# A change to a kernel

A Trainium2 kernel in Tile. Each change is traced through the code before it is run; then its result is given, and at the end why.

## The reference

~~~python
import numpy as np
def setup_inputs():
    batch, seq, dim = 32, 1024, 2048
    return {
        "grad_output": np.random.randn(batch, seq, dim).astype(np.float32),
    }
def reference(grad_output: np.ndarray) -> np.ndarray:
    return np.sum(grad_output, axis=(0, 1)).astype(np.float32)
import numpy as _np_drawn
_drawn = setup_inputs
def setup_inputs():
    _np_drawn.random.seed(23049383)
    return _drawn()
~~~

## The kernel

This version passes the check below.

~~~python
from contextlib import ExitStack
import concourse.bass as bass
import concourse.tile as tile
from concourse import bass_utils, mybir
from concourse._compat import with_exitstack
P = 128
SLOTS = 3
TILE = 8
TILES = 30
WIDE = 4
DIRECT = 13
LAST = (1, 1)
LOOPS = 9
LANES = 4
FILLER = 256
LEFT = ((0, 512, 1), (512, 512, 2), (1024, 512, 3))
RIGHT = ((1536, 256, 0), (1792, 256, 1))
@with_exitstack
def kernel_body(
    ctx: ExitStack,
    tc: tile.TileContext,
    grad_output: bass.AP,
    out: bass.AP,
):
    nc = tc.nc
    fp32 = mybir.dt.float32
    D = out.shape[-1]
    flat = grad_output.rearrange("b s d -> (b s) d")
    R = flat.shape[0]
    assert (1 + TILE * TILES + DIRECT + sum(LAST)) * P == R
    assert TILES == SLOTS * (LOOPS + 1) and (DIRECT - 1) % LANES == 0
    const_pool = ctx.enter_context(tc.tile_pool(name="const", bufs=1))
    psum_pool = ctx.enter_context(tc.tile_pool(name="psum", bufs=1, space=bass.MemoryType.PSUM))
    ring = const_pool.tile([P, SLOTS * TILE * D], fp32)
    head = const_pool.tile([P, D], fp32)
    ones = const_pool.tile([P, 1], fp32)
    warm = const_pool.tile([1, 1], fp32)
    res = head[0:1, :]
    psum = psum_pool.tile([P, 6 * 512], fp32)
    one, vec, end, used, mm, cp, done = (
        tc.alloc_semaphore(n) for n in ("one", "vec", "end", "used", "mm", "cp", "done")
    )
    head_in = tc.alloc_semaphore("head")
    slot_in = [tc.alloc_semaphore(f"slot{s}") for s in range(SLOTS)]
    row_in = [tc.alloc_semaphore(f"row{j}") for j in range(LANES + 1)]
    last_in = [tc.alloc_semaphore(f"last{i}") for i in range(2 * len(LAST))]
    def rows(at, m):
        return ring[:, at * D : (at + m) * D]
    at_row = 0
    loads = []
    def load(m, dst, lane, after=None, first=None, lo=0, hi=D):
        nonlocal at_row
        if first is None:
            first = at_row
            at_row += P * m
        src = flat[first : first + P * m].rearrange("(p m) d -> p m d", p=P)[:, :, lo:hi]
        loads.append((dst.rearrange("p (m d) -> p m d", m=m), src, lane, after))
    load(1, head[:], head_in)
    for k in range(TILES):
        s = k % SLOTS
        load(TILE, rows(s * TILE, TILE), slot_in[s], (vec, k - 2) if k >= SLOTS else None)
    load(1, rows(LANES, 1), row_in[LANES], (vec, TILES - 2))
    for i in range(DIRECT - 1):
        j = i % LANES
        load(1, rows(j, 1), row_in[j], (used, i - LANES + 1) if i >= LANES else (vec, TILES - 2))
    cut = RIGHT[0][0]
    final = []
    at = (SLOTS * TILE - WIDE) * D
    for lo, hi, pieces in ((0, cut, LEFT), (cut, D, RIGHT)):
        first = at_row
        for m in LAST:
            lane = last_in[len(final)]
            n = m * (hi - lo)
            load(m, ring[:, at : at + n], lane, (end, 1), first, lo, hi)
            final.append((at, m, lo, hi, pieces, lane))
            first += P * m
            at += n
    def issue(dst, src, lane, after):
        dma = nc.sync.dma_start(out=dst, in_=src)
        if after is not None:
            dma._wait_ge(*after)
        dma.then_inc(lane, 16)
    section = tc.tile_critical(no_gpsimd_drain=True)
    section.__enter__()
    for x in loads:
        issue(*x)
    nc.gpsimd.memset(ones[:], 1.0).then_inc(one, 1)
    def take(engine, lane):
        engine.wait_ge(lane, 16).then_inc(lane, -16)
    def vadd(at, other, n):
        return nc.vector.tensor_add(out=rows(at, n), in0=rows(at, n), in1=other)
    def settle():
        nc.vector.drain(fusable=False)
    def fold(at, n):
        return vadd(at, rows(at + n, n), n)
    def tile_sum(s):
        at, before = s * TILE, (s - 1) % SLOTS * TILE
        take(nc.vector, slot_in[s])
        settle()
        vadd(at, rows(before, WIDE), WIDE).then_inc(vec, 1)
        settle()
        return fold(at, WIDE)
    take(nc.vector, slot_in[0])
    fold(0, WIDE)
    nc.vector.wait_ge(head_in, 16)
    settle()
    vadd(0, head[:], 1)
    with nc.vector.Fori(0, LOOPS):
        for s in (1, 2, 0):
            tile_sum(s)
    tile_sum(1)
    tile_sum(2).then_inc(end, 1)
    at = (SLOTS - 1) * TILE
    settle()
    fold(at, 2)
    settle()
    fold(at, 1).then_inc(end, 1)
    sums = {}
    for b, (lo, n, g) in enumerate(LEFT + RIGHT):
        sums[lo] = psum[32 * g : 32 * g + 1, 512 * b : 512 * b + n]
    ready = {}
    def add(at, pieces, base=0, wait=None, used=None, start=False, stop=False):
        for lo, n, g in pieces:
            x = at + lo - base
            mat = nc.tensor.matmul(sums[lo], lhsT=ones[:], rhs=ring[:, x : x + n], start=start, stop=stop)
            if wait is not None:
                mat._wait_ge(*wait)
                wait = None
            if stop:
                mat.then_inc(mm, 1)
                ready[lo] = len(ready) + 1
        if used is not None:
            mat.then_inc(used, 1)
    nc.tensor.wait_ge(one, 1)
    add(LANES * D, LEFT + RIGHT, wait=(row_in[LANES], 16), start=True)
    with nc.tensor.Fori(0, (DIRECT - 1) // LANES):
        for j in range(LANES):
            take(nc.tensor, row_in[j])
            if FILLER:
                nc.tensor.matmul(
                    psum[0:1, 5 * 512 : 5 * 512 + FILLER], lhsT=ones[:], rhs=ring[:, j * D : j * D + FILLER], start=True, stop=True
                )
            add(j * D, LEFT + RIGHT, used=used)
    add((SLOTS - 1) * TILE * D, LEFT + RIGHT, wait=(end, 2))
    for f, (at, m, lo, hi, pieces, lane) in enumerate(final):
        for j in range(m):
            stop = f % len(LAST) == len(LAST) - 1 and j == m - 1
            add(at + j * (hi - lo), pieces, lo, wait=None if j else (lane, 16), stop=stop)
    nc.scalar.copy(out=warm[:], in_=ones[0:1, :])._wait_ge(one, 1)
    for k, (lo, n, g) in enumerate(LEFT + RIGHT):
        copy = nc.vector.tensor_copy if k % 2 else nc.scalar.copy
        copy(out=res[:, lo : lo + n], in_=sums[lo])._wait_ge(mm, ready[lo]).then_inc(cp, 1)
    nc.sync.dma_start(out=out[None, :], in_=res)._wait_ge(cp, len(ready)).then_inc(done, 16)
    section.__exit__(None, None, None)
    with tc.tile_critical(no_gpsimd_drain=True):
        nc.sync.wait_ge(done, 16)
_INS = ['grad_output']
_OUTS = [((2048,), 'float32')]
def kernel(**inputs):
    import numpy as _np
    import concourse.bacc as _bacc
    import concourse.tile as _tile
    from concourse import mybir as _mybir
    from concourse.bass_utils import run_bass_kernel_spmd as _run
    nc = _bacc.Bacc("TRN2", target_bir_lowering=False, num_devices=1)
    arrays, args = {}, []
    for name in _INS:
        a = _np.ascontiguousarray(inputs[name])
        if a.dtype.kind in "iu":
            a = a.astype(_np.int64)
        arrays[f"in_{name}_dram"] = a
        args.append(nc.dram_tensor(f"in_{name}_dram", a.shape, _mybir.dt.from_np(a.dtype), kind="ExternalInput").ap())
    for i, (shape, dtype) in enumerate(_OUTS):
        dt = _mybir.dt.from_np(_np.dtype(dtype))
        args.append(nc.dram_tensor(f"out_{i}_dram", shape, dt, kind="ExternalOutput").ap())
    with _tile.TileContext(nc) as tc:
        kernel_body(tc, *args)
    r = _run(nc, [arrays], core_ids=[0])
    got = tuple(r.results[0][f"out_{i}_dram"] for i in range(len(_OUTS)))
    return got[0]
~~~

## The check

Each version is built for the chip and then run in the instruction-level simulator with its race detector on. The run must end, and the outputs must be finite and agree with the reference within bounds. A version can fail by a data race, a semaphore race, a deadlock, NaN or inf, wrong values, a read of memory that it has not written, or a refusal by the build. The simulator fills memory that was never written with NaN and refuses most reads of bytes that still belong to an earlier tile. Tile gives a tile its slot at its first write; tiles of one tag take their slots in the order in which the code first writes them, while other ready work may be reordered; a deadlock over slots is found when the kernel is built.

## Change 1, to the kernel above

~~~diff
--- before.py
+++ after.py
@@ -6,15 +6,16 @@
 P = 128
 SLOTS = 3
 TILE = 8
+FIRST = 4
 TILES = 30
 WIDE = 4
-DIRECT = 13
-LAST = (1, 1)
+SINGLES = 9
+LAST = 2
 LOOPS = 9
 LANES = 4
 FILLER = 256
-LEFT = ((0, 512, 1), (512, 512, 2), (1024, 512, 3))
-RIGHT = ((1536, 256, 0), (1792, 256, 1))
+LEFT = ((0, 512, 0), (512, 512, 1), (1024, 512, 2))
+RIGHT = ((1536, 256, 2), (1792, 256, 3))
 @with_exitstack
 def kernel_body(
     ctx: ExitStack,
@@ -27,23 +28,21 @@
     D = out.shape[-1]
     flat = grad_output.rearrange("b s d -> (b s) d")
     R = flat.shape[0]
-    assert (1 + TILE * TILES + DIRECT + sum(LAST)) * P == R
-    assert TILES == SLOTS * (LOOPS + 1) and (DIRECT - 1) % LANES == 0
+    assert (1 + FIRST + TILE * TILES + SINGLES + LAST) * P == R
+    assert TILES == SLOTS * (LOOPS + 1) and SINGLES % LANES == 1
     const_pool = ctx.enter_context(tc.tile_pool(name="const", bufs=1))
     psum_pool = ctx.enter_context(tc.tile_pool(name="psum", bufs=1, space=bass.MemoryType.PSUM))
     ring = const_pool.tile([P, SLOTS * TILE * D], fp32)
     head = const_pool.tile([P, D], fp32)
     ones = const_pool.tile([P, 1], fp32)
     warm = const_pool.tile([1, 1], fp32)
-    res = head[0:1, :]
-    psum = psum_pool.tile([P, 6 * 512], fp32)
-    one, vec, end, used, mm, cp, done = (
-        tc.alloc_semaphore(n) for n in ("one", "vec", "end", "used", "mm", "cp", "done")
-    )
-    head_in = tc.alloc_semaphore("head")
+    psum = psum_pool.tile([P, 3 * 512], fp32)
+    names = ("one", "zero", "vec", "step", "used", "mm", "cp", "done")
+    one, zero, vec, step, used, mm, cp, done = (tc.alloc_semaphore(n) for n in names)
     slot_in = [tc.alloc_semaphore(f"slot{s}") for s in range(SLOTS)]
     row_in = [tc.alloc_semaphore(f"row{j}") for j in range(LANES + 1)]
-    last_in = [tc.alloc_semaphore(f"last{i}") for i in range(2 * len(LAST))]
+    last_in = [tc.alloc_semaphore(f"last{i}") for i in range(2 * LAST)]
+    head_in = tc.alloc_semaphore("head")
     def rows(at, m):
         return ring[:, at * D : (at + m) * D]
     at_row = 0
@@ -56,70 +55,78 @@
         src = flat[first : first + P * m].rearrange("(p m) d -> p m d", p=P)[:, :, lo:hi]
         loads.append((dst.rearrange("p (m d) -> p m d", m=m), src, lane, after))
     load(1, head[:], head_in)
+    load(FIRST, rows(0, FIRST), slot_in[0])
     for k in range(TILES):
-        s = k % SLOTS
-        load(TILE, rows(s * TILE, TILE), slot_in[s], (vec, k - 2) if k >= SLOTS else None)
-    load(1, rows(LANES, 1), row_in[LANES], (vec, TILES - 2))
-    for i in range(DIRECT - 1):
-        j = i % LANES
-        load(1, rows(j, 1), row_in[j], (used, i - LANES + 1) if i >= LANES else (vec, TILES - 2))
+        s = (k + 1) % SLOTS
+        load(TILE, rows(s * TILE, TILE), slot_in[s], (vec, k - 1) if k > 1 else None)
+    free = (vec, TILES - 1)
+    at = TILE
+    single_at = [at + LANES] + [at + j for j in range(LANES)]
+    for i in range(SINGLES):
+        j = 0 if i == 0 else 1 + (i - 1) % LANES
+        load(1, rows(single_at[j], 1), row_in[j], (used, i - LANES) if i > LANES else free)
+    at = (TILE + LANES + 1) * D
+    final = []
     cut = RIGHT[0][0]
-    final = []
-    at = (SLOTS * TILE - WIDE) * D
     for lo, hi, pieces in ((0, cut, LEFT), (cut, D, RIGHT)):
-        first = at_row
-        for m in LAST:
+        for j in range(LAST):
+            n = hi - lo
             lane = last_in[len(final)]
-            n = m * (hi - lo)
-            load(m, ring[:, at : at + n], lane, (end, 1), first, lo, hi)
-            final.append((at, m, lo, hi, pieces, lane))
-            first += P * m
+            load(1, ring[:, at : at + n], lane, free, at_row + j * P, lo, hi)
+            final.append((at, lo, pieces, lane, j == LAST - 1))
             at += n
-    def issue(dst, src, lane, after):
+    section = tc.tile_critical(no_gpsimd_drain=True)
+    section.__enter__()
+    for dst, src, lane, after in loads:
         dma = nc.sync.dma_start(out=dst, in_=src)
         if after is not None:
             dma._wait_ge(*after)
         dma.then_inc(lane, 16)
-    section = tc.tile_critical(no_gpsimd_drain=True)
-    section.__enter__()
-    for x in loads:
-        issue(*x)
     nc.gpsimd.memset(ones[:], 1.0).then_inc(one, 1)
     def take(engine, lane):
         engine.wait_ge(lane, 16).then_inc(lane, -16)
+    def settle():
+        nc.vector.drain(fusable=False)
     def vadd(at, other, n):
         return nc.vector.tensor_add(out=rows(at, n), in0=rows(at, n), in1=other)
-    def settle():
-        nc.vector.drain(fusable=False)
-    def fold(at, n):
-        return vadd(at, rows(at + n, n), n)
-    def tile_sum(s):
-        at, before = s * TILE, (s - 1) % SLOTS * TILE
-        take(nc.vector, slot_in[s])
-        settle()
-        vadd(at, rows(before, WIDE), WIDE).then_inc(vec, 1)
-        settle()
-        return fold(at, WIDE)
+    nc.vector.memset(psum[:, : 2 * 512], 0.0).then_inc(zero, 1)
     take(nc.vector, slot_in[0])
-    fold(0, WIDE)
     nc.vector.wait_ge(head_in, 16)
-    settle()
     vadd(0, head[:], 1)
     with nc.vector.Fori(0, LOOPS):
         for s in (1, 2, 0):
-            tile_sum(s)
-    tile_sum(1)
-    tile_sum(2).then_inc(end, 1)
-    at = (SLOTS - 1) * TILE
+            at, before = s * TILE, (s - 1) % SLOTS * TILE
+            take(nc.vector, slot_in[s])
+            settle()
+            vadd(at, rows(before, WIDE), WIDE).then_inc(vec, 1)
+            settle()
+            vadd(at, rows(at + WIDE, WIDE), WIDE)
     settle()
-    fold(at, 2)
-    settle()
-    fold(at, 1).then_inc(end, 1)
+    n_vec, n_step = TILES - SLOTS, 0
+    height = WIDE
+    for s, to in ((1, 3), (2, 2), (0, 1)):
+        at, before = s * TILE, (s - 1) % SLOTS * TILE
+        take(nc.vector, slot_in[s])
+        add = vadd(at, rows(before, height), height).then_inc(vec, 1)
+        if n_step:
+            add._wait_ge(step, n_step)
+        n_vec += 1
+        after = (vec, n_vec)
+        height = TILE
+        while height > to:
+            n = min(height // 2, height - to)
+            height -= n
+            vadd(at, rows(at + height, n), n)._wait_ge(*after).then_inc(step, 1)
+            n_step += 1
+            after = (step, n_step)
+    summed = after
     sums = {}
-    for b, (lo, n, g) in enumerate(LEFT + RIGHT):
-        sums[lo] = psum[32 * g : 32 * g + 1, 512 * b : 512 * b + n]
-    ready = {}
-    def add(at, pieces, base=0, wait=None, used=None, start=False, stop=False):
+    for bank, pieces in enumerate((LEFT, RIGHT)):
+        for lo, n, g in pieces:
+            sums[lo] = psum[32 * g : 32 * g + 1, 512 * bank : 512 * bank + n]
+    n_mm = 0
+    def add(at, pieces, base=0, wait=None, start=False, stop=False):
+        nonlocal n_mm
         for lo, n, g in pieces:
             x = at + lo - base
             mat = nc.tensor.matmul(sums[lo], lhsT=ones[:], rhs=ring[:, x : x + n], start=start, stop=stop)
@@ -128,32 +135,39 @@
                 wait = None
             if stop:
                 mat.then_inc(mm, 1)
-                ready[lo] = len(ready) + 1
-        if used is not None:
-            mat.then_inc(used, 1)
+                n_mm += 1
+        return mat
     nc.tensor.wait_ge(one, 1)
-    add(LANES * D, LEFT + RIGHT, wait=(row_in[LANES], 16), start=True)
-    with nc.tensor.Fori(0, (DIRECT - 1) // LANES):
-        for j in range(LANES):
-            take(nc.tensor, row_in[j])
+    nc.tensor.wait_ge(zero, 1)
+    add(single_at[0] * D, LEFT + RIGHT, wait=(row_in[0], 16), start=True)
+    with nc.tensor.Fori(0, (SINGLES - 1) // LANES):
+        for at, lane in zip(single_at[1:], row_in[1:]):
+            take(nc.tensor, lane)
             if FILLER:
                 nc.tensor.matmul(
-                    psum[0:1, 5 * 512 : 5 * 512 + FILLER], lhsT=ones[:], rhs=ring[:, j * D : j * D + FILLER], start=True, stop=True
+                    psum[96:97, 2 * 512 : 2 * 512 + FILLER], lhsT=ones[:], rhs=rows(at, 1)[:, :FILLER], start=True, stop=True
                 )
-            add(j * D, LEFT + RIGHT, used=used)
-    add((SLOTS - 1) * TILE * D, LEFT + RIGHT, wait=(end, 2))
-    for f, (at, m, lo, hi, pieces, lane) in enumerate(final):
-        for j in range(m):
-            stop = f % len(LAST) == len(LAST) - 1 and j == m - 1
-            add(at + j * (hi - lo), pieces, lo, wait=None if j else (lane, 16), stop=stop)
+            add(at * D, LEFT + RIGHT).then_inc(used, 1)
+    add(0, LEFT + RIGHT, wait=summed)
+    for at, lo, pieces, lane, stop in final:
+        add(at, pieces, lo, wait=(lane, 16), stop=stop)
     nc.scalar.copy(out=warm[:], in_=ones[0:1, :])._wait_ge(one, 1)
-    for k, (lo, n, g) in enumerate(LEFT + RIGHT):
-        copy = nc.vector.tensor_copy if k % 2 else nc.scalar.copy
-        copy(out=res[:, lo : lo + n], in_=sums[lo])._wait_ge(mm, ready[lo]).then_inc(cp, 1)
-    nc.sync.dma_start(out=out[None, :], in_=res)._wait_ge(cp, len(ready)).then_inc(done, 16)
+    parts = []
+    at = 2 * TILE * D
+    for bank, (pieces, copy) in enumerate(((LEFT, nc.scalar.copy), (RIGHT, nc.vector.tensor_copy))):
+        n = pieces[0][1]
+        lo, hi = 32 * pieces[0][2], 32 * pieces[-1][2] + 32
+        ready = len(LEFT) if bank == 0 else n_mm
+        res = ring[lo:hi, at : at + n]
+        copy(out=res, in_=psum[lo:hi, 512 * bank : 512 * bank + n])._wait_ge(mm, ready).then_inc(cp, 1)
+        parts.append((pieces[0][0], n, len(pieces), ring[lo:hi:32, at : at + n]))
+        at += n
+    for i, (lo, n, g, res) in enumerate(parts):
+        dst = out[lo : lo + g * n].rearrange("(g n) -> g n", g=g)
+        nc.sync.dma_start(out=dst, in_=res)._wait_ge(cp, i + 1).then_inc(done, 16)
     section.__exit__(None, None, None)
     with tc.tile_critical(no_gpsimd_drain=True):
-        nc.sync.wait_ge(done, 16)
+        nc.sync.wait_ge(done, 32)
 _INS = ['grad_output']
 _OUTS = [((2048,), 'float32')]
 def kernel(**inputs):
~~~

### Trace

1. Diff inventory.
 - Constants: `FIRST = 4`, `SINGLES = 9`, `LAST = 2`; LEFT uses quadrants 0, 1, 2 and RIGHT uses 2, 3.
 - Allocation: `psum` is 3 banks; `res` in `head` is gone; semaphores `zero` and `step` are new, `end` is gone.
 - Loads: a four-row load goes to slot 0; tiles start in slot 1; singles go to rows 12 and 8..11; finals go from row 13.
 - Vector: a PSUM memset, the loop inlined, and a tail on `vec`/`step`.
 - Tensor: sums in banks 0 and 1, filler in bank 2, waits on `zero` and `summed`.
 - Output: one ACT copy, one Vector copy, two stores waiting on `cp` 1 and 2, `done` at 32.

2. Counts. 1 + 4 + 240 + 9 + 2 = 256, times 128 gives 32768, which is R. 30 = 3 × 10 and 9 % 4 = 1. Both asserts hold. SBUF does not grow, and PSUM shrinks from six banks to three.

3. Can a tile load overwrite a slot still in use? Load k goes to `(k + 1) % SLOTS` and waits `vec >= k - 1`.
 - k = 0 and 1 go to slots 1 and 2 with no wait.
 - k = 2 goes to slot 0 after vec 1. That is the add into slot 1 that reads rows 0..3, after the FIRST data was taken and settled.
 - k = 15 goes to slot 1 after vec 14. That add belongs to tile 13 and reads slot 1 as `before`; tile 12's fold was drained earlier.
 - k = 29 goes to slot 0 after vec 28, the add that reads slot 0.
 
 The subtraction on each `slot_in` precedes the add that releases its slot. This closes.

4. Does the head add order correctly? `take(nc.vector, slot_in[0])` and `wait_ge(head_in, 16)` precede `vadd(0, head[:], 1)`, and the first loop trip has `settle()` before it reads rows 0..3. It holds.

5. Tail by hand. The loop gives vec 27, then a drain.
 - s=1: rows 8..11 += 0..3 (vec 28); rows 8..11 += 12..15 after vec 28 (step 1); n = min(2, 1) = 1, so row 8 += row 11 after step 1 (step 2). Height is 3.
 - s=2: `add._wait_ge(step, 2)`, rows 16..18 += 8..10 (vec 29); rows 16..19 += 20..23 (step 3); rows 16..17 += 18..19 (step 4). Height is 2.
 - s=0: rows 0..1 += 16..17 after step 4 (vec 30); then folds of 4, 2 and 1 rows give steps 5, 6, 7.
 
 `summed` is (step, 7), and every dependent pair has a completion wait. The Trainium skill's VectorE page says its queue's drain alone does not make a read after write safe; here semaphores or explicit drains stand between. All rows are counted once.

6. Is slot 1 free at `free = (vec, 29)`? The vec 29 add waits on step 2, so rows 11..15 have been read, and it reads rows 8..10 itself. The singles use rows 12 and 8..11. The finals use 2 × 1536 + 2 × 512 = 4096 elements from row 13, which is rows 13 and 14. Nothing overlaps.

7. Single lanes. i = 0 goes to row 12 on `row_in[0]`. i = 1..4 fill rows 8..11, and i = 5..8 wait `used` 1..4. The loop makes two trips; each take subtracts 16 before the matmuls that raise `used`. Trip 1 gives used 1..4 and trip 2 gives 5..8. Sync waits for used 1, which needs only loads already issued, so no cycle forms.

8. Do starts in bank 0 clear each other? Three groups sit in bank 0 at partitions 0, 32 and 64; two sit in bank 1 at 64 and 96. The skill's PSUM page gives the zero region as bank × quadrants written, so the groups are independent. The filler has bank 2, quadrant 3, alone.

9. Does the wide evacuation read unwritten PSUM? ACT reads `psum[0:96, 0:512]` and Vector reads `psum[64:128, 512:768]`. `nc.vector.memset(psum[:, : 2 * 512], 0.0)` covers both, in fp32, and PE waits `zero`. ACT starts at mm 3, when all LEFT stops are complete; PE then writes only bank 1. Vector reads bank 1 at mm 5. No bank is shared at that time.

10. Result memory. `res` lies in row 16, slot 2: columns 0..511 on partitions 0..95, and 512..767 on 64..127. The last reader of row 16 is the vec 30 add, ordered through step 7 and mm. The stores read partitions 0, 32, 64 and 64, 96 by a dim 0 step, shapes [3, 512] and [2, 256], matching the 1536 and 512 outputs.

11. Who meets `cp`? Both copies end in `.then_inc(cp, 1)`: one on ScalarE after mm 3, one on VectorE after mm 5. The stores use `_wait_ge(cp, i + 1)`, so the LEFT store waits for cp ≥ 1. Is ACT's increment always the first? VectorE waits only on `mm`, raised by TensorE, and TensorE never waits on `cp`. If ACT is late, Vector's 256-column copy can raise cp to 1 and the LEFT store starts while ACT's 96-partition copy is still unfinished. mm 3 comes before mm 5, but that orders when the copies may begin, not when they end. The old store waited for all five increments, so their order did not matter. The new wait for 1 can be met by either engine's increment. This stays open and is a fault.

12. Remaining waits. cp ≥ 2 needs both copies, so the second store is sound. `done` at 32 needs both full stores. `vec` and `step` are raised only by Vector, `mm` and `used` only by TensorE.

13. Weighing. The arithmetic, slots and PSUM layout close. The one fault is the `cp` wait of 1 with two unordered producers on one semaphore. In usual timing ACT probably finishes first and the values would be right, but the ambiguous wait exists on every schedule, and a race detector should name it as a semaphore race ahead of any data race on `res`.

Verdict before the run: it fails with a semaphore race (chance of passing: 8 in 100).

### Result

The version failed with a semaphore race.

~~~text
SemaphoreRace: DVE (I-213) increments semaphore 106:cp from 1 to 2 and is not ordered after SP (I-214)'s wait for it >= 1, which can be met by Activation (I-212) (incremented it to 1) and also by this update: on hardware the wait may pass after either.
~~~

## Trying a fix

Step 11 found this fault: semaphore 106:cp is raised by Activation (I-212) and DVE (I-213), and SP (I-214) waits for 1. Each store needs the count of its own copy, so the repair gives each bank's copy a semaphore.

~~~diff
--- before.py
+++ after.py
@@ -38,6 +38,7 @@
     warm = const_pool.tile([1, 1], fp32)
     psum = psum_pool.tile([P, 3 * 512], fp32)
-    names = ("one", "zero", "vec", "step", "used", "mm", "cp", "done")
-    one, zero, vec, step, used, mm, cp, done = (tc.alloc_semaphore(n) for n in names)
+    names = ("one", "zero", "vec", "step", "used", "mm", "done")
+    one, zero, vec, step, used, mm, done = (tc.alloc_semaphore(n) for n in names)
+    cp = [tc.alloc_semaphore(f"cp{i}") for i in range(2)]
     slot_in = [tc.alloc_semaphore(f"slot{s}") for s in range(SLOTS)]
     row_in = [tc.alloc_semaphore(f"row{j}") for j in range(LANES + 1)]
@@ -160,10 +161,10 @@
         ready = len(LEFT) if bank == 0 else n_mm
         res = ring[lo:hi, at : at + n]
-        copy(out=res, in_=psum[lo:hi, 512 * bank : 512 * bank + n])._wait_ge(mm, ready).then_inc(cp, 1)
+        copy(out=res, in_=psum[lo:hi, 512 * bank : 512 * bank + n])._wait_ge(mm, ready).then_inc(cp[bank], 1)
         parts.append((pieces[0][0], n, len(pieces), ring[lo:hi:32, at : at + n]))
         at += n
     for i, (lo, n, g, res) in enumerate(parts):
         dst = out[lo : lo + g * n].rearrange("(g n) -> g n", g=g)
-        nc.sync.dma_start(out=dst, in_=res)._wait_ge(cp, i + 1).then_inc(done, 16)
+        nc.sync.dma_start(out=dst, in_=res)._wait_ge(cp[i], 1).then_inc(done, 16)
     section.__exit__(None, None, None)
     with tc.tile_critical(no_gpsimd_drain=True):
~~~

Each store now waits on a semaphore that only its own copy raises, once, so no other engine can meet the wait. The two entries of parts follow the bank order, so the indices agree. The patch adds one semaphore and no memory, and done still reaches 32. What remains is a second fault hidden behind the first, such as the stores' partition step of 32 or a data race in the tail; the recount shows none. Chance of passing: 88 in 100.

The patched version passed the check.

The run confirms that giving each copy its own semaphore removes the race; the patched version was not run on a chip. The patch cures the fault: `_wait_ge(cp[i], 1)` can be met only by the copy that fills that store's source. It gives up no overlap and no part of the change. Making both stores wait for 2 on the old `cp` would also mend it, at the price of holding the LEFT store for the RIGHT copy.

## Why change 1 failed

The deciding rule is the check's: for a wait for at least a count, an increment that the wait did not count but that could meet it in place of a counted one must be ordered after the wait, or after the increments that it counted. VectorE's increment was ordered after neither.

A chip could be harmed, by the code's own logic. If VectorE finishes first, the LEFT store reads `ring` while ScalarE is still writing it, and output columns 0..1535 may be stale. How often that order would occur is not known.

Before the change, the single store waited for all five increments, `len(ready)`.

The trace in hindsight. The forecast was right, and step 11 decided it. Step 13 also expected ScalarE to finish first in usual timing, which matches the order of the two increments in the message.

Recounted: `vec` ends at 30, `step` at 7, `mm` at 5, `used` at 8, and the finals fill rows 13 and 14.

The failing result alone leaves the values that steps 3 to 10 lead to open. The patched version keeps those loads, folds and PSUM layout unchanged, so the check accepts them. On a chip they are not run.

To carry over. When one store that waited for all copies is split into several with partial counts, check that no count can be reached before the copy whose data that store reads has finished, and that every increment which the wait does not count is ordered after the wait or after the increments that it counts. Two engines incrementing one semaphore support a wait for the total, but not a wait for the first increment, unless something orders them.
